# A change to a kernel

A Trainium2 kernel in raw Bass. Each change is traced through the code before it is run; then its result is given, and at the end why.

## The inputs

From the reference program:

~~~python
D_MODEL = 1024
BATCH = 1
SEQ = 128
DEPTH = 2
DEC_BATCH = 1
DEC_SEQ = 512
PAST_LEN = 128
GRID_W = 64
HEAD_DIM = 64
N_Q_HEADS = 8
N_KV_HEADS = 2
Q_PER_KV = N_Q_HEADS // N_KV_HEADS
ATTN_W = N_Q_HEADS * HEAD_DIM
KV_W = N_KV_HEADS * HEAD_DIM
WINDOW = 128
BLOCK = 128
ATTN_SCALE = 0.125
ROPE_THETA = 10000.0
NEG = -1e30
RWKV_HEADS = 4
RWKV_W = RWKV_HEADS * HEAD_DIM
DECAY_RANK = 64
ICLR_RANK = 64
GATE_RANK = 128
SHIFT_WIDTH = 3
DECAY_SCALE = 0.6065306597126334
GN_EPS = 64e-5
RWKV_IN_W = 3 * RWKV_W + GATE_RANK + 2 * DECAY_RANK + 2 * ICLR_RANK
RWKV_SPLITS = (RWKV_W, 2 * RWKV_W, 3 * RWKV_W, 3 * RWKV_W + GATE_RANK,
               3 * RWKV_W + GATE_RANK + 2 * DECAY_RANK)
FNET_GROUPS = 4
FNET_W = FNET_GROUPS * HEAD_DIM
MIX_W = ATTN_W + RWKV_W + FNET_W
IN_W = ATTN_W + 2 * KV_W + RWKV_IN_W + FNET_W
IN_SPLITS = (ATTN_W, ATTN_W + KV_W, ATTN_W + 2 * KV_W, ATTN_W + 2 * KV_W + RWKV_IN_W)
D_FF = -(-8 * D_MODEL // (3 * 256)) * 256
RMS_EPS = 1e-6
~~~

The reference program's inputs, by name, type and shape:

~~~text
x_prompt: float32 [1, 128, 1024]
x_sample: float32 [1, 512, 1024]
cache_k: float32 [1, 2, 128, 2, 64]
cache_v: float32 [1, 2, 128, 2, 64]
state_rwkv: float32 [1, 2, 2, 4, 64, 64]
c: float32 [1, 1024]
c_ctx: float32 [1024]
w_ada: float32 [2, 1024, 6144]
b_ada: float32 [2, 6144]
norm_mix_g: float32 [2, 1024]
norm_ffn_g: float32 [2, 1024]
w_in: float32 [2, 1024, 2176]
w_out: float32 [2, 1024, 1024]
attn_sink: float32 [2, 8]
rwkv_shift_w: float32 [2, 3, 1152]
rwkv_w0: float32 [2, 2, 256]
rwkv_w_up: float32 [2, 2, 64, 256]
rwkv_a0: float32 [2, 2, 256]
rwkv_a_up: float32 [2, 2, 64, 256]
rwkv_g_up: float32 [2, 128, 256]
rwkv_k_k: float32 [2, 256]
rwkv_k_a: float32 [2, 256]
rwkv_r_k: float32 [2, 4, 64]
rwkv_ln_g: float32 [2, 256]
rwkv_ln_b: float32 [2, 256]
ffn_w_in: float32 [2, 1024, 5632]
ffn_w_out: float32 [2, 2816, 1024]
norm_final_g: float32 [1024]
~~~

## The kernel

This version passes the check below. Parts that the changes do not touch are left out, as marked.

~~~python
import math
import numpy as np
import concourse.bass as bass
from concourse import mybir
from contextlib import ExitStack
D = 1024
NC_ = 128
NL = 512
T = NL + NC_
DEPTH = 2
KT = D // 128
DFF = 2816
# ... lines 13 to 17 left out
LCH = NL // CH
# ... lines 19 to 36 left out
def chunk_order():
    proj = [("rw", i) for i in range(5)] + [("q", 0), ("q", 1), ("k", 0), ("v", 0), ("fn", 0), ("fn", 1)]
    order = [(0, "ada", i) for i in range(4)]
    for l in range(DEPTH):
# ... lines 41 to 54 left out
        for part, (a, b) in enumerate(PARTS):
# ... lines 56 to 60 left out
CHUNK_AT = {c: i for i, c in enumerate(CHUNKS)}
NCHUNK = len(CHUNKS)
DMAS = {"ada": 1, "rw": 1, "q": 4, "k": 1, "v": 1, "fn": 1, "wo": 3, "f1": 2, "f2": 1}
def ready_counts():
    tot, out = [0] * SLOTS, []
    for i, (_, kind, _) in enumerate(CHUNKS):
# ... lines 67 to 72 left out
def split_units():
# ... lines 74 to 79 left out
    for part, (a, b) in enumerate(PARTS):
        u += [(("f2", m, part), ("f2", 4 * part + m // 2), m % 2, b - a) for m in range(KT)]
    return u
UNITS = split_units()
NUNIT = len(UNITS)
UNIT_OF = {x[0]: n for n, x in enumerate(UNITS)}
NPROJ = UNIT_OF[("out", 0)]
FFN0 = UNIT_OF[("gate", 0)]
PAIR_ENDS = (1, 3, 5)
ROW_EARLY, ROW_LATE = (0, 1, 2, 3, 6, 7), (4, 5)
ROW_AT = {k: n for n, k in enumerate(ROW_EARLY + ROW_LATE)}
ROW_LO = {0: 9, 1: 10, 2: 11, 3: 12, 4: 2, 5: 3, 6: 15, 7: 16}
LAST_UNIT = {x[1]: n for n, x in enumerate(UNITS)}
def item_order():
    o = [("small", 0), ("inv", 0)]
    o += [("rw", m) for m in range(9)]
    def lora(kind, t):
        return [(kind, t, 0), (kind, t, 1)]
    o += [("q", 0), ("q", 1)] + lora("w", 0) + [("q", 2), ("q", 3)]
    o += [("k", 0), ("v", 0), ("fn", 0), ("kvT", 0), ("fn", 1)]
    o += [("kk", 0), ("kk", 1)] + lora("w", 1) + lora("a", 0) + lora("a", 1)
    o += [("kinv", 0), ("kinv", 1), ("ft1", 0), ("ft1", 1), ("ft1", 2)]
    o += [("bonus", 0), ("bonus", 1), ("ft2", 0), ("ft2", 1)]
    o += [("out", m) for m in range(KT)] + [("inv", 1)]
    for i in range(NPLAIN):
        o += [("gate", i), ("up", i)]
    for part in range(len(PARTS)):
        o += [("f2", m, part) for m in range(KT)]
    return o
ATT_A = (0, 1)
ATT_B = (2, 3, 4)
ITEMS = item_order()
ITEM_AT = {x: i for i, x in enumerate(ITEMS)}
POST = [(kind, t) for kind in ("mean", "var", "vinv", "g") for t in range(2)]
POST_AT = {x: i for i, x in enumerate(POST)}
NITEM = len(ITEMS)
assert NITEM % 2 == 0 and len(ITEM_AT) == NITEM
def key_tiles(b):
    if b == 4:
        return [("lat", 4)]
    near = [("lat", t) for t in (b - 1, b, b + 1) if 0 <= t <= 3]
    return [("cache", 0)] + near if b == 3 else near + [("cache", 0)]
def key_runs(b):
    near = [t for kind, t in key_tiles(b) if kind == "lat"]
    runs = [("lat", near[0], len(near))]
    if b < 4:
        runs.insert(0 if b == 3 else 1, ("cache", 0, 1))
    return runs
ATT = [(b, j) for b in ATT_A + ATT_B for j in range(4)]
NATT_A = 4 * len(ATT_A)
NATT = len(ATT)
def mask_cols(b):
    if b == 4:
        return 0, 128
    return {0: (256, 640), 3: (0, 384)}.get(b, (128, 640))
def latent_groups(ht):
    return [[(0, ht, 0, 0), (2, ht, 1, 3), (1, ht, 0, 1), (3, ht, 1, 2)],
            [(0, ht, 0, 2), (2, ht, 1, 1), (1, ht, 0, 3), (3, ht, 1, 0)]]
CTX_GROUP = 2
GROUPS = latent_groups(0) + [[(0, 0, 0, 4), (2, 1, 0, 4), (1, 0, 1, 4), (3, 1, 1, 4)]] + latent_groups(1)
NPAIR = sum(len(g) for g in GROUPS)
def chain_steps(group):
    per_chain = {}
    for p, ht, d, t in group:
        for hf in ((0, 1) if d == 0 else (1, 0)):
            per_chain.setdefault((ht, d), []).append((p, ht, d, t, hf, 2 * t + hf))
    return [step for steps in zip(*per_chain.values()) for step in steps]
def first_touch(g, d, t):
    return g in (0, 3) or (g == CTX_GROUP and d == 0)
def needs_state(chunk, d):
    return chunk != (LCH - 1 if d == 0 else 0)
def y_order(group):
    seen, out = {}, []
    for s in chain_steps(group):
        seen[s[0]] = seen.get(s[0], 0) + 1
        if seen[s[0]] == 2:
            out.append(s[:4])
    return out
def state_plan():
    plan, n, cur = {}, 0, {}
    for g, group in enumerate(GROUPS):
        for p, ht, d, t in group:
            if g in (0, CTX_GROUP, 3):
                cur[(ht, d)] = (0, None)
        for (p, ht, d, t, hf, ck) in chain_steps(group):
            plan[(ht, g, d, ck)] = cur[(ht, d)]
            if needs_state(ck, d):
# ... lines 167 to 172 stand in the diff
    a, b = PARTS[part]
    return range(FAST[part], b - NPLAIN)
def part_of(si):
    return [p for p in range(len(PARTS)) if si in fast_pairs(p)][0]
class Signal:
    def __init__(self, sem, per_layer, primed=0):
        self.sem, self.per, self.made, self.primed = sem, per_layer, 0, primed
    def __call__(self, n=1):
        self.made += n
        return self.sem
    def upto(self, l, n):
        assert l * self.per + n + self.primed > 0
        return l * self.per + n + self.primed
    def check(self, name, extra=0):
        if self.made - extra != DEPTH * self.per:
            print("SIGNAL", name, "makes", self.made - extra, "in all, declared per layer", self.per)
        return self.made - extra == DEPTH * self.per
class Own:
    def __init__(self, eng, sem):
        self.eng, self.sem, self.n = eng, sem, 0
    def after(self, ins):
        self.n += 1
        ins.then_inc(self.sem, 1)
        self.eng.wait_ge(self.sem, self.n)
def build(nc, I, O):
    f32 = mybir.dt.float32
    f32r = mybir.dt.float32r
    ALU = mybir.AluOpType
    ACT = mybir.ActivationFunctionType
    AX = mybir.AxisListType
    MUL, ADD, SUB, MAX = ALU.mult, ALU.add, ALU.subtract, ALU.max
    ctx = ExitStack()
    with ctx:
        def sb(name, shape):
            return ctx.enter_context(nc.sbuf_tensor(name, shape, f32))
        signals = {}
        def sig(name, per, primed=0):
            s = Signal(ctx.enter_context(nc.semaphore(name)), per, primed)
            signals[name] = s
            return s
        def sem(name):
            return ctx.enter_context(nc.semaphore(name))
        x = sb("x", [128, KT, T])
        ring = sb("ring", [128, SLOTS, SLOT_W])
        def over(name, shape, dt):
            with nc.sbuf_tensor(name, shape, dt) as t_:
                return t_
        with ExitStack() as states:
            MN, *St = [states.enter_context(nc.sbuf_tensor(n_, s_, f32)) for n_, s_ in (
                ("MN", [128, 4, 2, 2, 64]), ("St0", [128, 2, 2, 64]), ("St1", [128, 2, 2, 64]))]
        Sf = over("Sf", [128, 3, 512], f32)
        dft_rows = over("dft_rows", [128, 1536], f32)
        SfR = ctx.enter_context(nc.sbuf_tensor("SfR", [128, 1536], f32r))
        mrow = sb("mrow", [128, 128])
        masks = sb("masks", [128, 2, 256])
        near = sb("near", [128, 2, 4, 64])
        eye64 = sb("eye64", [128, 64])
        attmask = sb("attmask", [128, 640])
        mats = sb("mats", [128, 9, 128])
        reset = sb("reset", [128, T])
        lora = sb("lora", [128, 3, 256])
        prow = sb("prow", [NPR, 128])
        par = sb("par", [128, NPR])
        cvec = sb("cvec", [128, 16])
        csil = sb("csil", [128, KT, 32])
        csil_s = sb("csil_s", [128, 16])
        mod = sb("mod", [128, 48, 2])
        gain = sb("gain", [128, 2, KT, 2])
        rcol = sb("rcol", [128, 5])
        root_table = sb("root_table", [128, 1])
        sink = sb("sink", [128, 8])
        nsink = sb("nsink", [128, 8])
        omka = sb("omka", [128, 2])
        eps = sb("eps", [128, 3])
        mid = sb("mid", [128, 2, NCH])
        end = sb("end", [128, 2, NCH])
        emid = sb("emid", [128, 2, 2, NCH])
        eend = sb("eend", [128, 2, NCH])
        back = sb("back", [128, 2, NCH])
        dec = sb("dec", [128, 2, 2, NCH])
# ... lines 253 to 370 left out
        ps = [PS[:, i, :] for i in range(8)]
# ... lines 372 to 382 left out
        def chunk_at(key):
            return side_at[SIDE.index(key)] if key in SIDE else ring[:, CHUNK_AT[key] % SLOTS, :]
        def landed(e, key):
            if key in SIDE:
                e.wait_ge(side_ready[SIDE.index(key)], 16)
# ... lines 388 to 442 left out
        qmn_ps, qmn_sb = sig("qmn_ps", n2), sig("qmn_sb", n2)
# ... lines 444 to 484 left out
        def unit_weights(l, u):
            _, ck, g, nk = UNITS[u]
            raw_w = chunk_at((l,) + ck)[:, 0:2 * nk * 128].rearrange("p (k c) -> p k c", k=nk)
# ... lines 488 to 503 left out
            return (l,) + ck, raw_w[:, :, 128 * g:128 * g + 128], parts[0], parts[1]
# ... lines 505 to 522 left out
        def fast_in(q):
            first, second, left, right = slice(0, 4), slice(4, 8), slice(0, TH), slice(TH, T)
# ... lines 525 to 549 left out
        def _(e):
# ... lines 551 to 578 left out
            for n, (l, kind, i) in enumerate(CHUNKS):
# ... lines 580 to 642 left out
        def _(e):
# ... lines 644 to 652 left out
            for l in range(DEPTH):
# ... lines 654 to 703 left out
                def unit_diagonals(g):
                    for n, (p, ht, d, t) in enumerate(GROUPS[g]):
# ... lines 706 to 709 left out
                    for n, (p, ht, d, t) in enumerate(GROUPS[g]):
# ... lines 711 to 742 left out
        def _(e):
# ... lines 744 to 768 left out
            for l in range(DEPTH):
# ... lines 770 to 841 left out
                def unit(u, order, total, first=0):
                    name, ck, g, nk = UNITS[u]
# ... lines 844 to 852 left out
                    for n, (k, p) in enumerate(order, first):
# ... lines 854 to 1043 left out
                def attention(first, last_pair, items_before):
                    for q_ in range(2):
                        e.wait_ge(acc_free[q_].sem, acc_free[q_].upto(l, (items_before + 1 - q_) // 2))
                    def scores(m):
# ... lines 1048 to 1051 left out
                        for kind, t, nt in key_runs(b):
                            w = 128 * nt
                            for g in range(2):
                                r = slice(64 * g, 64 * g + 64)
# ... lines 1056 to 1071 left out
                    def values(m):
# ... lines 1073 to 1077 left out
                        tiles = key_tiles(b)
                        for c, (kind, t) in enumerate(tiles):
                            for g in range(2):
                                v = (ckv[:, 1, 64 * g:64 * g + 64] if kind == "cache"
                                     else vtok[:, 128 * t + 64 * g:128 * t + 64 * g + 64])
                                mm(bank[64 * g:64 * g + 64, 0:128], v, PT[:, m % 4, c, g, :],
                                   start=(c == 0), stop=(c == len(tiles) - 1))
# ... lines 1085 to 1101 left out
                rows_of = (slice(0, 64), slice(64, 128))
# ... lines 1103 to 1106 left out
                def recurrence(first, last_group, items_before, pairs_before):
# ... lines 1108 to 1110 left out
                    halves = [(hd, ck, rows_of[ck], rows_of[1 - ck]) for hd in range(2) for ck in range(2)]
                    def products(g, n):
# ... lines 1113 to 1115 left out
                        tiles = [(hd, rows_of[hd], rows_of[ck], rows_of[1 - ck],
                                  slice(128 * t + 64 * ck, 128 * t + 64 * ck + 64)) for ck in range(2) for hd in range(2)]
                        for hd, hs, cs, os, c in tiles:
                            mm(ps[2 * p + hd][cs, 128:256], H[hs, B_ + d, c], H[hs, d:d + 3:2, c], start=True, stop=True)
                        for hd, hs, cs, os, c in tiles:
                            mm(ps[2 * p + hd][cs, 256:320], H[hs, A_ + d, c], H[hs, B_ + d, c], start=True, stop=True)
                        for hd, hs, cs, os, c in tiles:
                            last = mm(ps[2 * p + hd][cs, 0:128], H[hs, K_ + d, c], H[hs, d:d + 3:2, c], start=True, stop=True)
                        last.then_inc(prod_ps(), 1)
                    def token_tiles(g, n):
# ... lines 1126 to 1131 left out
                        c = slice(128 * t, 128 * t + 128)
# ... lines 1133 to 1137 left out
                    def squares(g, n):
                        p = GROUPS[g][n][0]
                        e.wait_ge(near_sb.sem, near_sb.upto(l, 4 * g + n + 1))
                        for hd, ck, cs, os in halves:
                            mm(ps[2 * p + 1][cs, 64 * hd:64 * hd + 64], LP[p][cs, hd, BA, :], D1[p][cs, hd, :],
                               start=True, stop=True)
                        for hd, ck, cs, os in halves:
# ... lines 1145 to 1148 left out
                    for g in range(first, last_group):
                        group = GROUPS[g]
                        ng = len(group)
                        base = ng * g
                        for ht in sorted({q[1] for q in group}):
                            e.wait_ge(scaled_ready.sem, scaled_ready.upto(l, ht + 1))
                            e.wait_ge(ar_done.sem, ar_done.upto(l, ht + 1))
                        if g > first:
                            e.wait_ge(st_sb.sem, st_sb.upto(l, nchain[0]))
                            e.wait_ge(y_sb.sem, y_sb.upto(l, base))
# ... lines 1159 to 1164 left out
                        if g in (0, 3):
                            state_in(group[0][1])
# ... lines 1167 to 1176 left out
                        gx = 6 * base
                        def copied(rnd, n):
                            e.wait_ge(left_sb.sem, left_sb.upto(l, gx + (rnd - 1) * ng + n + 1))
                        twos = [[(n, group[n][0], n % 2) for n in two_] for two_ in ((0, 1), (2, 3))]
                        def sides(there, i):
                            hd, ck, cs, os = halves[i]
                            return hd, (os if there else cs), cs, slice(64 * hd, 64 * hd + 64)
                        for two_ in twos:
# ... lines 1185 to 1193 left out
                            for n, p, there in two_:
                                e.wait_ge(diag_sb.sem, diag_sb.upto(l, base + n + 1))
                                e.wait_ge(unit_sb.sem, unit_sb.upto(l, base + n + 1))
# ... lines 1197 to 1203 left out
                        for two_ in twos:
                            for n, p, there in two_:
                                copied(2, n)
                            for i in range(4):
                                for n, p, there in two_:
                                    hd, far, own_, c = sides(there, i)
                                    last = mm(ps[2 * p + 1][own_, c], D4I[p][far, hd, :], W_[p][far, hd, :],
                                              start=True, stop=True)
                                    if i == 3:
                                        last.then_inc(right_ps(), 1)
                            for i in range(4):
                                for n, p, there in two_:
                                    hd, far, own_, c = sides(there, i)
                                    last = mm(ps[2 * p][own_, c], LP[p][own_, hd, KA, :], TOK[p][own_, tV, c],
                                              start=True, stop=True)
                                    if i == 3:
                                        last.then_inc(left_ps(), 1)
                        for two_ in twos:
                            for n, p, there in two_:
                                copied(3, n)
                            for i in range(4):
                                for n, p, there in two_:
                                    hd, far, own_, c = sides(there, i)
                                    last = mm(ps[2 * p + 1][far, c], FAR[p][own_, hd, :], Y_[p][own_, hd, :],
                                              start=True, stop=True)
                                    if i == 3:
                                        last.then_inc(right_ps(), 1)
                            for i in range(4):
                                for n, p, there in two_:
                                    hd, far, own_, c = sides(there, i)
                                    last = mm(ps[2 * p][far, 192 * hd:192 * hd + 192], Y_[p][own_, hd, :],
                                              a_w1_and_far(p, own_, hd), start=True, stop=True)
                                    if i == 3:
                                        last.then_inc(left_ps(), 1)
                        for two_ in twos:
                            for n, p, there in two_:
                                copied(4, n)
                            for i in range(4):
                                for n, p, there in two_:
                                    hd, far, own_, c = sides(there, i)
                                    last = mm(ps[2 * p + 1][own_, c], NN[p][far, hd, :], NT[p][far, 0, hd, :],
                                              start=True, stop=True)
                                    if i == 3:
                                        last.then_inc(right_ps(), 1)
                            for i in range(4):
                                for n, p, there in two_:
                                    hd, far, own_, c = sides(there, i)
                                    mm(ps[2 * p][own_, 192 * hd + 128:192 * hd + 192], NT[p][far, 0, hd, :],
                                       NN[p][far, hd, :], start=True, stop=True)
                            for i in range(4):
                                for n, p, there in two_:
                                    hd, far, own_, c = sides(there, i)
                                    last = mm(ps[2 * p][own_, 192 * hd:192 * hd + 128], NT[p][far, 1, hd, :],
                                              VV[p][far, hd, :], start=True, stop=True)
                                    if i == 3:
                                        last.then_inc(left_ps(), 1)
                        for two_ in twos:
                            for n, p, there in two_:
                                copied(5, n)
                            for i in range(4):
                                for n, p, there in two_:
                                    hd, far, own_, c = sides(there, i)
                                    last = mm(ps[2 * p + 1][far, c], NN[p][own_, hd, :], N2T[p][own_, 0, hd, :],
                                              start=True, stop=True)
                                    if i == 3:
                                        last.then_inc(right_ps(), 1)
                            for i in range(4):
                                for n, p, there in two_:
                                    hd, far, own_, c = sides(there, i)
                                    last = mm(ps[2 * p][far, 192 * hd:192 * hd + 128], N2T[p][own_, 1, hd, :],
                                              VV[p][own_, hd, :], start=True, stop=True)
                                    if i == 3:
                                        last.then_inc(left_ps(), 1)
                        for two_ in twos:
                            for n, p, there in two_:
                                copied(6, n)
                            for i in range(4):
                                for n, p, there in two_:
                                    hd, far, own_, c = sides(there, i)
                                    last = mm(ps[2 * p][own_, 128 * hd:128 * hd + 128], N4I[p][far, hd, :],
# ... lines 1284 to 1310 stand in the diff
                                e.wait_ge(ctx_zero.sem, ctx_zero.upto(l, 1))
                            elif need is None:
                                e.wait_ge(s0_sb.sem, s0_sb.upto(l, 2 * ht + d + 1))
                            else:
                                e.wait_ge(st_sb.sem, st_sb.upto(l, need))
                            if needs_state(ck, d):
                                for o in rows_of:
                                    last = mm(ps[2 * p + 1 - hf][o, 256:320], MN[o, p, 0, hf, :], St[ht][o, d, slot, :],
                                              start=False, stop=True, skip_group_check=True)
                                last.then_inc(st_ps(), 1)
                                nchain[0] += 1
                            for o in rows_of:
                                last = mm(ps[2 * p + hf][o, 192:256], St[ht][o, d, slot, :], Qt[p][o, hf, :],
                                          start=False, stop=True, skip_group_check=True)
                            seen[p] = seen.get(p, 0) + 1
                            if seen[p] == 2:
                                last.then_inc(y_ps(), 1)
                            if g in (0, 3) and i in (4, 5):
                                n = i - 4
                                assert GROUPS[g + 1][n][0] == order[n][0]
                                e.wait_ge(y_sb.sem, y_sb.upto(l, base + n + 1))
                                token_tiles(g + 1, n)
                            if g in (0, 3) and i in (6, 7):
                                products(g + 1, i - 6)
                                ahead_ = 2
                    e.wait_ge(st_sb.sem, st_sb.upto(l, nchain[0]))
                    e.wait_ge(y_sb.sem, y_sb.upto(l, len(GROUPS[0]) * last_group))
                recurrence(0, CTX_GROUP, ITEM_AT[("out", 0)], NATT_A)
                attention(NATT_A, NATT, ITEM_AT[("out", 0)])
                recurrence(CTX_GROUP, len(GROUPS), ITEM_AT[("out", 0)], NATT)
                ahead = l + 1 if l + 1 < DEPTH else None
                def post_begin(name):
                    i, lat, cx = post_item(name)
                    if i >= 2:
                        e.wait_ge(post_free[i % 2].sem, post_free[i % 2].upto(l, i // 2))
                    return lat, cx
                early = [(k, p) for k in ROW_EARLY for p in range(3)]
                late = [(k, p) for k in ROW_LATE for p in range(3)]
                n0, n1 = 9, 6
                for t in range(2):
                    lat, cx = post_begin(("mean", t))
                    both(lat, cx, mean64, 0, 1, ush[:, 2 + t, :]).then_inc(post_ready(), 1)
                unit(NPROJ, early[:n0], 3 * KT)
                for t in range(2):
                    lat, cx = post_begin(("var", t))
                    e.wait_ge(ysq_ready.sem, ysq_ready.upto(l, t + 1))
                    quarters(lat, mean64[:, 48:80], 0, 1, e01[:, t, :]).then_inc(post_ready(), 1)
                unit(NPROJ, early[n0:], 3 * KT, n0)
                unit(NPROJ + 1, early[:n1], 3 * KT)
                for t in range(2):
                    lat, cx = post_begin(("vinv", t))
                    e.wait_ge(var_inv.sem, var_inv.upto(l, t + 1))
                    spread(lat, cx, e01[:, t, 0:QW]).then_inc(post_ready(), 1)
                unit(NPROJ + 1, early[n1:], 3 * KT, n1)
                for t in range(2):
                    lat, cx = post_begin(("g", t))
                    both(lat, cx, lora[:, 2, 128 * t:128 * t + 128], 0, 1, ush[:, 6, :]).then_inc(post_ready(), 1)
                post_taken(e, l, ("g", 0))
                post_taken(e, l, ("g", 1))
                if ahead:
                    ada_rows(0, ahead)
                unit(NPROJ, late, 3 * KT, len(early))
                unit(NPROJ + 1, late, 3 * KT, len(early))
                for m in range(2, KT):
                    unit(NPROJ + m, early + late, 3 * KT)
                    pair_part(1, m - 2)
                    if ahead and m == 3:
                        ada_cols(0, ahead)
                        ada_rows(1, ahead)
                    if ahead and m == 5:
                        ada_cols(1, ahead)
                        ada_rows(2, ahead)
                pair_part(1, KT - 2)
                if ahead:
                    ada_cols(2, ahead)
                    ada_rows(3, ahead)
                else:
                    warm(4)
                pair_part(1, KT - 1)
                warm(3)
# ... lines 1391 to 1417 left out
        def _(e):
# ... lines 1419 to 1436 left out
            def norm_shift(l, which):
                dst = h_hi if which else in_hi
                for k in range(KT):
                    e.wait_ge(h_scaled.sem, h_scaled.upto(l, which * KT + k + 1))
                    for s, (a, b) in enumerate(STREAMS):
# ... lines 1442 to 1446 left out
            for l in range(DEPTH):
# ... lines 1448 to 1510 left out
                for r, name in enumerate((("q", 0), ("q", 1), ("q", 2), ("q", 3), ("k", 0))):
# ... lines 1512 to 1629 left out
                def recurrence(first, last_group):
                    for g in range(first, last_group):
                        group = GROUPS[g]
                        ng = len(group)
                        base = ng * g
# ... lines 1635 to 1638 left out
                        for d in range(2) if g in (0, 3) else ():
                            ht = group[0][1]
                            e.wait_ge(s0_ps.sem, s0_ps.upto(l, 2 * ht + 2))
                            ck = 0 if d == 0 else LCH - 1
                            act(St[ht][:, d, 0, :], ps[7][:, 64 * d:64 * d + 64], ACT.Copy,
                                scale=emid[:, ht, d, ck:ck + 1]).then_inc(s0_sb(), 1)
                        def tokens(n):
                            p = group[n][0]
                            e.wait_ge(tok_ps.sem, tok_ps.upto(l, base + n + 1))
                            act(TOK[p].rearrange("p (b a) t -> p b (a t)", b=2), PS[:, 2 * p:2 * p + 2, 256:512],
                                ACT.Copy).then_inc(tok_sb(), 1)
                        def left_copy(rnd, n):
                            p = group[n][0]
                            e.wait_ge(left_ps.sem, left_ps.upto(l, 6 * base + (rnd - 1) * ng + n + 1))
                            if rnd > 1:
                                e.wait_ge(right_sb.sem, right_sb.upto(l, 5 * base + (rnd - 2) * ng + n + 1))
# ... lines 1655 to 1676 left out
                        for n, (p, ht, d, t) in enumerate(group):
                            e.wait_ge(ug_ps.sem, ug_ps.upto(l, base + n + 1))
# ... lines 1679 to 1684 left out
                recurrence(0, CTX_GROUP)
# ... lines 1686 to 1688 left out
                recurrence(CTX_GROUP, len(GROUPS))
# ... lines 1690 to 1722 left out
                for k in range(KT):
                    e.wait_ge(hl_ready.sem, hl_ready.upto(l, KT + k + 1))
                    for s, (a, b) in enumerate(STREAMS):
# ... lines 1726 to 1832 left out
        def _(e):
# ... lines 1834 to 1849 left out
            def gains(l, which, part=0):
                k = slice(0, KT) if which else slice(4 * part, 4 * part + 4)
# ... lines 1852 to 1868 left out
            def norm_scale(l, which, tiles, low=True):
# ... lines 1870 to 1874 left out
                for k in tiles:
                    for s, (a, b) in enumerate(STREAMS):
# ... lines 1877 to 1879 left out
                if tiles[-1] == KT - 1:
# ... lines 1881 to 1883 left out
                if low:
                    for k in tiles:
                        low_part(l, which, k)
            def low_part(l, which, k):
                hi, lo = (h_hi, h_lo) if which else (in_hi, in_lo)
                e.wait_ge(h_ready.sem, h_ready.upto(l, which * KT + k + 1))
                for s, (a, b) in enumerate(STREAMS):
# ... lines 1891 to 1900 left out
            for l in range(DEPTH):
# ... lines 1902 to 1954 left out
                def prep(t, step):
# ... lines 1956 to 2002 left out
                    elif step == 11:
                        for d, (to, of, at, edge) in enumerate(((slice(1, CH), slice(0, CH - 1), slice(1, CH), 0),
                                                                (slice(0, CH - 1), slice(1, CH), slice(0, CH - 1), CH - 1))):
# ... lines 2006 to 2028 left out
                for r, steps in enumerate((("forward", "backward"), (1, 2), (3, 4), (), ())):
# ... lines 2030 to 2080 left out
                            inverse(m - 1)
                        if m - first in between:
                            kind, step = between[m - first]
                            kind(step)
                e.wait_ge(ld_par.sem, ld_par.upto(l, ld_par.per))
                V.tensor_scalar(nsink[:, :], sink[:, :], -1.0, None, MUL).then_inc(nsink_ready(), 1)
                e.wait_ge(nsink_ready.sem, nsink_ready.upto(l, 1))
                e.wait_ge(mcol_ps.sem, mcol_ps.upto(l, 12))
                own.after(V.tensor_tensor(mod[:, 16:48, :], ps[5][:, 32:96].rearrange("p (m s) -> p m s", s=2),
                                          par[:, PR_ADA + 16:PR_ADA + 48].unsqueeze(2).to_broadcast([128, 32, 2]), ADD))
                gains(l, 1)
                def second(step):
                    prep(1, step)
                attention(0, NATT_A, {4: (bonus, 0), 7: (bonus, 1)})
                def row_lower(k):
                    e.wait_ge(row_high.sem, row_high.upto(l, ROW_AT[k] + 1))
                    V.tensor_tensor(row_lo[:, ROW_LO[k], :], row_of_out[k], row_hi[k],
                                    SUB).then_inc(row_low(), 1)
                def mirror(f):
                    taken(e, l, ("ft2", f))
                    even, odd = uf[:, f, 1:NH], uf[:, f, NH + 1:NL]
                    own.after(V.tensor_tensor(G5[:, 0:NH - 1], even, odd, SUB))
                    own.after(V.tensor_tensor(even, even, odd, ADD))
                    V.tensor_copy(odd, G5[:, NH - 2::-1]).then_inc(ft_done(), 1)
                    e.wait_ge(ft_done.sem, ft_done.upto(l, f + 1))
                nchain = [0]
                def recurrence(first, last_group):
                    for g in range(first, last_group):
                        group = GROUPS[g]
                        ng = len(group)
                        base = ng * g
                        if g == 0:
                            prep(1, 5)
                            prep(1, 6)
                        def factors(n):
                            p, ht, d, t = group[n]
                            e.wait_ge(prod_ps.sem, prod_ps.upto(l, base + n + 1))
                            two = PS[:, 2 * p:2 * p + 2, :]
                            V.tensor_tensor(LP[p].rearrange("p h a t -> p h (a t)"), two[:, :, 0:256],
                                            masks[:, d, :].unsqueeze(1).to_broadcast([128, 2, 256]),
                                            MUL).then_inc(lp_sb(), 1)
                            V.tensor_tensor(FAR_NEAR[p], two[:, :, 256:320].unsqueeze(1).to_broadcast([128, 2, 2, 64]),
                                            near[:, d, 0:2, :].unsqueeze(2).to_broadcast([128, 2, 2, 64]),
                                            MUL).then_inc(near_sb(), 1)
                        def right_copy(rnd, n):
                            p = group[n][0]
                            e.wait_ge(right_ps.sem, right_ps.upto(l, 5 * base + (rnd - 2) * ng + n + 1))
                            got = ps[2 * p + 1][:, 0:128].rearrange("p (h t) -> p h t", h=2)
                            if rnd in (4, 5):
                                V.tensor_tensor({4: NT, 5: N2T}[rnd][p],
                                                got.unsqueeze(1).to_broadcast([128, 2, 2, 64]),
                                                near[:, 0, 2:4, :].unsqueeze(2).to_broadcast([128, 2, 2, 64]),
                                                ADD).then_inc(right_sb(), 1)
                            elif rnd in (2, 6):
                                V.tensor_tensor((D4I if rnd == 2 else N4I)[p], got,
                                                eye64[:, :].unsqueeze(1).to_broadcast([128, 2, 64]),
                                                ADD).then_inc(right_sb(), 1)
                            else:
                                V.tensor_copy(Y_[p], got).then_inc(right_sb(), 1)
                        for n in range(ng):
                            factors(n)
                        for rnd in range(2, 7):
                            for n in range(ng):
                                right_copy(rnd, n)
                            if rnd != 3:
                                continue
                            if g == CTX_GROUP:
                                mirror(0)
                            if g < CTX_GROUP:
                                prep(1, 7 + 2 * g)
                            elif g == 3:
                                row_lower(ROW_EARLY[0])
                            elif g == 4:
                                row_lower(ROW_EARLY[2])
                        if g == CTX_GROUP:
                            mirror(1)
                        if g < CTX_GROUP:
                            prep(1, 8 + 2 * g)
                        elif g == 3:
                            row_lower(ROW_EARLY[1])
# ... lines 2161 to 2167 stand in the diff
                            V.tensor_tensor(MN[:, p, 0, :, :], two[:, :, 0:64],
                                            eye64[:, :].unsqueeze(1).to_broadcast([128, 2, 64]), ADD)
                            V.tensor_tensor(Qt[p], two[:, :, 64:128],
                                            row_of[ht][0][:, 2 + d, c].rearrange("p (c t) -> p c t", c=2), ADD)
# ... lines 2172 to 2185 stand in the diff
                                nchain[0] += 1
                            if p in [s_[0] for s_ in steps[i + 1:]]:
                                continue
                            n, (p, ht, d, t) = nseen, order[nseen]
                            nseen += 1
                            e.wait_ge(y_ps.sem, y_ps.upto(l, base + n + 1))
                            c = slice(128 * t, 128 * t + 128)
                            yc = ush[:, 2 + ht, c].rearrange("p (c t) -> p c t", c=2)
                            yp = PS[:, 2 * p:2 * p + 2, 192:256]
                            if first_touch(g, d, t):
                                V.tensor_copy(yc, yp).then_inc(y_sb(), 1)
                            else:
                                e.wait_ge(y_sb.sem, y_sb.upto(l, base + n))
                                V.tensor_tensor(yc, yc, yp, ADD).then_inc(y_sb(), 1)
                        if g == CTX_GROUP - 1:
                            e.wait_ge(y_ps.sem, y_ps.upto(l, base + len(group)))
                            V.memset(St[0][:, :, 0, :], 0.0)
                            V.memset(St[1][:, :, 0, :], 0.0).then_inc(ctx_zero(), 1)
                        if g == len(GROUPS) - 1:
                            row_lower(ROW_EARLY[5])
                recurrence(0, CTX_GROUP)
                attention(NATT_A, NATT, {2: (second, 11), 4: (second, 12)})
                recurrence(CTX_GROUP, len(GROUPS))
                e.wait_ge(y_sb.sem, y_sb.upto(l, y_sb.per))
                def post(name):
                    i, lat, cx = post_item(name)
                    e.wait_ge(post_ready.sem, post_ready.upto(l, i + 1))
                    return post_free[i % 2], lat, cx
                for t in range(2):
                    free, lat, cx = post(("mean", t))
                    y = ush[:, 2 + t, :]
                    V.tensor_tensor(y[:, 0:NL], y[:, 0:NL], lat[:, :], SUB)
                    V.tensor_tensor(y[:, NL:T], y[:, NL:T], cx[:, 0:NC_], SUB).then_inc(free(), 1)
                for t in range(2):
                    y = ush[:, 2 + t, :]
                    post_taken(e, l, ("var", t))
                    V.reciprocal(e01[:, t, 0:QW], e01[:, t, 0:QW]).then_inc(var_inv(), 1)
                for t in range(2):
                    y = ush[:, 2 + t, :]
                    free, lat, cx = post(("vinv", t))
                    V.tensor_tensor(y[:, 0:NL], y[:, 0:NL], lat[:, :], MUL)
                    V.tensor_tensor(y[:, NL:T], y[:, NL:T], cx[:, 0:NC_], MUL).then_inc(free(), 1)
                    post_taken(e, l, ("vinv", t))
                    own.after(V.tensor_scalar(y, y, par[:, PR_LNG + t:PR_LNG + t + 1], par[:, PR_LNB + t:PR_LNB + t + 1],
                                              MUL, ADD))
                    own.after(V.tensor_tensor(y, y, bonus_row[t], ADD))
                for t in range(2):
                    y = ush[:, 2 + t, :]
                    free, lat, cx = post(("g", t))
                    V.tensor_tensor(y[:, 0:NL], y[:, 0:NL], lat[:, :], MUL)
                    V.tensor_tensor(y[:, NL:T], y[:, NL:T], cx[:, 0:NC_], MUL).then_inc(free(), 1)
                for t in range(2):
                    row_lower(4 + t)
                def turned(k):
                    e.wait_ge(ld_grow, 16)
                    e.wait_ge(xo_ps, k + 1)
                    c = slice(128 * k, 128 * k + 128)
                    V.tensor_tensor(xo[:, 0:4, c], ps[4 + 2 * (k % 2)][:, :].rearrange("p (a t) -> p a t", a=4),
                                    grow[:, c].unsqueeze(1).to_broadcast([128, 4, 128]), MUL)
                    V.tensor_tensor(xo[:, 4, c], ps[7][:, 0:128], grow[:, c], MUL).then_inc(xo_sb, 1)
                def residual(name, m, gate_at, split):
                    free, lat, cx = ready(name)
                    for a, b, bank, at in ((0, split, lat, 0), (split, NL, cx, 0), (NL, T, cx, NL - split)):
                        if a < b:
                            s = 1 if a == NL else 0
                            last = V.scalar_tensor_tensor(x[:, m, a:b], bank[:, at:at + b - a],
                                                          mod[:, gate_at + m, s:s + 1], x[:, m, a:b], MUL, ADD)
                    last.then_inc(free(), 1)
                for m in range(KT):
                    residual(("out", m), m, 16, TH)
                norm_inverse(l, 1)
                norm_scale(l, 1, range(KT))
                def plain_gate(i):
                    free, lat, cx = ready(("gate", i))
                    e.wait_ge(hid_sig.sem, hid_sig.upto(l, i + 1))
                    e.sem_inc(free(), 1)
                def plain_up(i):
                    taken(e, l, ("gate", i))
                    free, lat, cx = ready(("up", i))
                    V.tensor_tensor(tmp[:, 0:TH], tmp[:, 0:TH], lat[:, 0:TH], MUL)
# ... lines 2266 to 2383 left out
def tables():
# ... lines 2385 to 2418 left out
    for g in range(2):
        o = slice(HD * g, HD * g + HD)
# ... lines 2421 to 2456 left out
~~~

## The check

Each version is built for the chip and then run in the instruction-level simulator with its race detector on. The run must end, and the outputs must be finite and agree with the reference within bounds. A version can fail by a data race, a semaphore race, a deadlock, NaN or inf, wrong values, a read of memory that it has not written, or a refusal by the build. The simulator fills memory that was never written with NaN and refuses most reads of bytes that still belong to an earlier tile.

## Change 1, to the kernel above

~~~diff
--- before.py
+++ after.py
@@ -167,6 +167,8 @@
                 n += 1
                 cur[(ht, d)] = (1 - cur[(ht, d)][0], n)
     return plan
+QUADS_AHEAD, QUADS_AT = 3, {2: 3}
+FACTORS_AT = {2: 2, 4: 3}
 A11, A12, S2_, S1_, S3_, S4_, A22 = range(7)
 T_AT = {S2_: 0, S1_: 1, S3_: 2, A22: 3}
 def fast_pairs(part):
@@ -1284,27 +1286,32 @@
                                               VV[p][far, hd, :], start=True, stop=True)
                                     if i == 3:
                                         last.then_inc(ug_ps(), 1)
-                        for n, (p, ht, d, t) in enumerate(group):
+                        def quads(n):
+                            p, ht, d, t = group[n]
                             e.wait_ge(ug_sb.sem, ug_sb.upto(l, base + n + 1))
-                            quads = [(rows_of[hd], hd, ps[2 * p + ck], rows_of[ck], slice(64 * hd, 64 * hd + 64))
+                            tiles = [(rows_of[hd], hd, ps[2 * p + ck], rows_of[ck], slice(64 * hd, 64 * hd + 64))
                                      for hd in range(2) for ck in range(2)]
-                            for o, hd, b, r, ho in quads:
+                            for o, hd, b, r, ho in tiles:
                                 mm(b[o, 0:128], UG[p][r, hd, 0, :], b_and_br(p, r, hd), start=True, stop=True)
-                            for o, hd, b, r, ho in quads:
+                            for o, hd, b, r, ho in tiles:
                                 mm(b[o, 128:192], TOK[p][r, tK, ho], TOK[p][r, tV, ho], start=True, stop=False)
-                            for o, hd, b, r, ho in quads:
+                            for o, hd, b, r, ho in tiles:
                                 mm(b[o, 128:192], TOK[p][r, tB, ho], UG[p][r, hd, 1, :], start=False, stop=True)
-                            for o, hd, b, r, ho in quads:
+                            for o, hd, b, r, ho in tiles:
                                 mm(b[o, 192:256], TOK[p][r, tV, ho], LP[p][r, hd, KR, :], start=True, stop=False,
                                    skip_group_check=True)
-                            for o, hd, b, r, ho in quads:
+                            for o, hd, b, r, ho in tiles:
                                 last = mm(b[o, 192:256], UG[p][r, hd, 1, :], LP[p][r, hd, BR, :], start=False,
                                           stop=False, skip_group_check=True)
                             last.then_inc(qmn_ps(), 1)
+                        for n in range(QUADS_AHEAD):
+                            quads(n)
                         seen = {}
                         order = y_order(group)
                         for i, (p, ht, d, t, hf, ck) in enumerate(chain_steps(group)):
                             n = [q[0] for q in group].index(p)
+                            if i in QUADS_AT:
+                                quads(QUADS_AT[i])
                             e.wait_ge(qmn_sb.sem, qmn_sb.upto(l, base + n + 1))
                             slot, need = PLAN[(ht, g, d, ck)]
                             if need is None and g == CTX_GROUP:
@@ -2161,7 +2168,8 @@
                         elif g == 4:
                             row_lower(ROW_EARLY[3])
                             row_lower(ROW_EARLY[4])
-                        for n, (p, ht, d, t) in enumerate(group):
+                        def chain_factors(n):
+                            p, ht, d, t = group[n]
                             e.wait_ge(qmn_ps.sem, qmn_ps.upto(l, base + n + 1))
                             c = slice(128 * t, 128 * t + 128)
                             two = PS[:, 2 * p:2 * p + 2, :]
@@ -2172,14 +2180,18 @@
                             V.tensor_tensor(MN[:, p, 1, :, :], two[:, :, 128:192],
                                             dec[:, ht, d, 2 * t:2 * t + 2].unsqueeze(2).to_broadcast([128, 2, 64]),
                                             MUL).then_inc(qmn_sb(), 1)
+                        for n in range(2):
+                            chain_factors(n)
                         order = y_order(group)
                         steps = chain_steps(group)
                         nseen = 0
                         for i, (p, ht, d, t, hf, ck) in enumerate(steps):
+                            if i in FACTORS_AT:
+                                chain_factors(FACTORS_AT[i])
                             if needs_state(ck, d):
                                 slot, need = PLAN[(ht, g, d, ck)]
                                 e.wait_ge(st_ps.sem, st_ps.upto(l, nchain[0] + 1))
-                                e.wait_ge(qmn_sb.sem, qmn_sb.upto(l, base + len(group)))
+                                e.wait_ge(qmn_sb.sem, qmn_sb.upto(l, base + [q[0] for q in group].index(p) + 1))
                                 V.scalar_tensor_tensor(St[ht][:, d, 1 - slot, :], ps[2 * p + 1 - hf][:, 256:320],
                                                        dec[:, ht, d, ck:ck + 1], MN[:, p, 1, hf, :], MUL,
                                                        ADD).then_inc(st_sb(), 1)
~~~

### Trace

1. The hunks, in order.
 - Constants: `QUADS_AHEAD, QUADS_AT = 3, {2: 3}` and `FACTORS_AT = {2: 2, 4: 3}`. These are step numbers, the same for every group.
 - TensorE: the loop over the group becomes `quads(n)`, with the local list renamed `tiles`. It touches banks `ps[2*p]` and `ps[2*p+1]`, columns 0:256, waits on `ug_sb` and increments `qmn_ps`. Pairs 0 to 2 are issued up front and pair 3 at chain step 2.
 - VectorE: the loop over the group becomes `chain_factors(n)`, which reads columns 0:192 of the two banks, writes `MN[:, p]` and `Qt[p]`, waits on `qmn_ps` and increments `qmn_sb`. Pairs 0 and 1 run up front, pair 2 at step 2, pair 3 at step 4.
 - VectorE chain step: the wait on `qmn_sb` falls from `base + len(group)` to `base + index + 1`.

2. Chain order of group 0, `[(0,0,0,0),(2,0,1,3),(1,0,0,1),(3,0,1,2)]`. There are two chains, keyed (0,0) and (0,1). Chain (0,0) holds p0 hf0, p0 hf1, p1 hf0, p1 hf1; chain (0,1) holds p2 hf1, p2 hf0, p3 hf1, p3 hf0. The zip gives pairs p0, p2, p0, p2, p1, p3, p1, p3. In group indices n this is 0, 1, 0, 1, 2, 3, 2, 3. Pair 2 is first needed at i=4 and pair 3 at i=5.

3. Group 0 by hand, base 0, layer 0. TensorE issues quads 0 to 2, so `qmn_ps` reaches 3. VectorE does factors 0 and 1, so `qmn_sb` reaches 2. At i=0 TensorE waits `qmn_sb` 1, at i=1 it waits 2; both are met. At i=2 it issues `quads(3)`, which needs `ug_sb` 4 from ScalarE's loop over the group; that loop's visible wait is on `ug_ps`, whose increments precede all the quads. `qmn_ps` becomes 4. VectorE at i=2 runs factors(2), giving `qmn_sb` 3; TensorE at i=4 waits 3. VectorE at i=4 runs factors(3) before its own `st_ps` wait, giving `qmn_sb` 4; TensorE at i=5 waits 4. No cycle arises in this shape.

4. Does `quads(3)` at i=2 strike a bank that VectorE holds? It writes the banks of p3, 6 and 7. VectorE at that time can be at p0 (banks 0, 1), p2 (4, 5) or `chain_factors(2)` on p1 (2, 3). Its own read of banks 6 and 7 comes later, behind `qmn_ps` 4, and TensorE's next write there, at i=5, comes behind `qmn_sb` 4. The banks are disjoint or ordered.

5. Does the smaller `qmn_sb` count leave `MN` unsafe? The step's `scalar_tensor_tensor` reads `MN[:, p, 1, hf, :]`, written by `chain_factors(index)`, whose final instruction gives increment base+index+1. Since the factors run in the order 0, 1, 2, 3 on one engine, that count names the right pair. The Trainium skill says a Vector read after a Vector write needs a semaphore; here the wait names the last write of that pair, and at a step with new factors the waited count is for a pair already signalled.

6. Group 1 has the same two-chain shape with t values 2, 1, 3, 0. The d=0 chain ends at ck 7 and the d=1 chain at ck 0, where `needs_state` is false, so the last steps skip the state matmul on both engines equally. The factor schedule matches as in step 3. Groups 3 and 4 are shaped likewise.

7. Group 2, the context group, is `[(0,0,0,4),(2,1,0,4),(1,0,1,4),(3,1,1,4)]`. The keys are (0,0), (1,0), (0,1), (1,1): four chains of two steps each. The zip takes one step from every chain: i=0 p0, i=1 p2, i=2 p1, i=3 p3, i=4 p0, i=5 p2, i=6 p1, i=7 p3. In n this is 0, 1, 2, 3, 0, 1, 2, 3. Pair 3 is first needed at i=3, while `FACTORS_AT` holds its factors until i=4. Does something else supply them?

8. Follow group 2 with base = 4·2 = 8.
 - TensorE: quads 0 to 2; i=0 waits `qmn_sb` 9, i=1 waits 10, i=2 issues `quads(3)` and waits 11.
 - VectorE: factors 0 and 1 give 9 and 10; i=0 and i=1 take `st_ps`; at i=2 `chain_factors(2)` gives 11 and the step completes.
 - TensorE at i=3: n = 3, so it waits `qmn_sb` to reach 12. This wait precedes both the state matmul, which increments `st_ps`, and the y matmul.
 - VectorE at i=3: 3 is not a key of `FACTORS_AT`. The step is (p3, ht 1, d 1, hf 1, ck 9). `needs_state(9, 1)` tests `9 != 0`, which is true, so VectorE waits `st_ps` at `nchain[0] + 1`, the increment from TensorE's step 3.
 TensorE waits for the twelfth `qmn_sb`; its only printed producer is `chain_factors(3)`, at VectorE's i=4, behind the `st_ps` wait. VectorE's second wait at i=3, `qmn_sb` base+4 = 12, would also be unmet.

9. Could another increment of `st_ps` release VectorE? The state matmul increments once per needing step, and both engines raise `nchain` under the same `needs_state` condition. After steps 0 to 2 the count is exactly `nchain`, with nothing running ahead, since TensorE cannot pass its in-order wait. `qmn_sb` likewise has the single increment in `chain_factors`. The cycle has no exit.

10. Remaining places. The names `quads` and `tiles` do not clash: `tiles` is local to `quads`. The increment totals for `qmn_ps` and `qmn_sb` stay four per group, so the per-layer signal check is unaffected. Operands are those of the earlier code. `token_tiles` at i 4 and 5, and `products` at 6 and 7, occur only for g in (0, 3) and use the first two pairs in y order, p0 and p2, after their `y_sb` wait.

11. Weighing. Groups 0 and 1 should run through with ordered banks, and no race was found there. Group 2 of the first layer meets a certain cycle on every schedule: TensorE at step 3 awaits `qmn_sb` 12, and VectorE at step 3 awaits the `st_ps` that TensorE has not issued. The forecast is a deadlock, in the context group.

Verdict before the run: it deadlocks (chance of passing: 2 in 100).

### Result

The version deadlocked.

~~~text
DeadlockException: Deadlock detected!
simulate(): machine quiescent with 25 timeline(s) still parked — deadlock:
  core 0 I-158: parked on SemWait { wait: SyncWait { sync_type: semaphore, id: 121, ant_name: Some("wl_ready"), wait_mode: sem_ge_imm, wait_value: Some(23), wait_reg: None }, receive_overhead_ns: 0 }
  core 0 I-18238: parked on SemWait { wait: SyncWait { sync_type: semaphore, id: 192, ant_name: Some("fin_ps"), wait_mode: sem_ge_imm, wait_value: Some(1), wait_reg: None }, receive_overhead_ns: 8 }
  core 0 I-22224: parked on SemWait { wait: SyncWait { sync_type: semaphore, id: 188, ant_name: Some("st_ps"), wait_mode: sem_ge_imm, wait_value: Some(18), wait_reg: None }, receive_overhead_ns: 11 }
[cut]
~~~

## Trying a fix

Step 8 found this cycle. I-22224's `st_ps` 18 is VectorE's context step 3: 8 + 6 + 3 earlier state matmuls make 17. `FACTORS_AT` must supply pair 3 by step 3 in every group; wl_ready 23 and fin_ps 1 likely follow. The message is cut.

~~~diff
--- before.py
+++ after.py
@@ -169,5 +169,5 @@
     return plan
 QUADS_AHEAD, QUADS_AT = 3, {2: 3}
-FACTORS_AT = {2: 2, 4: 3}
+FACTORS_AT = {2: 2, 3: 3}
 A11, A12, S2_, S1_, S3_, S4_, A22 = range(7)
 T_AT = {S2_: 0, S1_: 1, S3_: 2, A22: 3}
~~~

At step 3 `chain_factors(3)` now precedes the `st_ps` wait. Its own `qmn_ps` count comes from `quads(3)`, already issued at TensorE's step 2, so `qmn_sb` 12 arrives and TensorE proceeds. In the other groups pair 3 is needed only at step 5. No count or buffer changes. A race from the split loops in left-out lines could still surface, but the printed waits order banks, `MN` and `Qt`, so a pass is likely. Chance of passing: 88 in 100.

The patched version passed the check.

The pass confirms that step 3 is early enough for `chain_factors(3)` in every group; the patched version was not run on a chip. The patch cures the fault. It gives up one step of delay in groups 0, 1, 3 and 4. "by step 3 in every group" is false: only the context group needs that, and the others first use pair 3 at step 5. The 17 are `st_ps` increments, each ending two matmuls.

## Why change 1 failed

Each engine waits in its own program order, as the code shows, so a producer placed behind a wait on its own consumer never runs. Before the change every pair's quads and factors stood ahead of the first chain step, so no group's step order mattered to them. A chip would hang too (not run); the Trainium skill's hang-debugging page lists unsatisfiable semaphore waits as a cause.

The trace in hindsight. The forecast was right. Steps 7 and 8 decided it. Step 1 calls all the new constants step numbers; only the keys of `QUADS_AT` and `FACTORS_AT` are, while their values are pair indices and `QUADS_AHEAD` is a count of pairs.

Step 5 has a false generality: "at a step with new factors the waited count is for a pair already signalled". In group 2, step 2 issues `chain_factors(2)` and then waits 11, that very pair's count, as step 8 itself shows. The wait still orders the read. In the patched version the same holds at step 3 of that group.

Step 3 leaned on left-out ScalarE lines for `ug_sb`. The value 18 settles that groups 0 and 1 of the first layer got through their state steps, and the pass settles the rest.

To carry over. When work is moved to fixed step numbers inside a chain shared by groups, list the step order of each group shape and check that no producer stands, on its own engine, behind a wait that can be met only after a consumer of its result has gone ahead.
